# A change to a kernel

A Trainium2 kernel in Tile. Each change is traced through the code before it is run; then its result is given, and at the end why.

## The inputs

From the reference program:

~~~python
D_MODEL = 1024
BATCH = 1
SEQ = 2048
DEPTH = 2
N_A_LAYERS = DEPTH // 2
N_B_LAYERS = DEPTH - N_A_LAYERS
SSM_EXPAND = 2
D_INNER = SSM_EXPAND * D_MODEL
SSM_HEAD_DIM = 64
SSM_HEADS = D_INNER // SSM_HEAD_DIM
SSM_GROUPS = 4
SSM_STATE = 128
CONV_WIDTH = 4
CHUNK = 256
CONV_DIM = D_INNER + 2 * SSM_GROUPS * SSM_STATE
SSM_IN_DIM = D_INNER + CONV_DIM + SSM_HEADS
MLA_HEADS = 16
QK_NOPE = 64
QK_ROPE = 32
V_HEAD = 64
Q_LORA = 384
KV_LORA = 256
ROPE_BASE = 10000.0
Q_BLOCK = 128
MLA_IN_DIM = Q_LORA + MLA_HEADS * V_HEAD
EPS = 1e-6
kernel_name = "yoco_mamba2_mla_hybrid"
~~~

The reference program's inputs, by name, type and shape:

~~~text
x: float32 [1, 2048, 1024]
positions: int32 [1, 2048]
g_pre: float32 [2, 1024]
ssm_w_in: float32 [1, 1024, 5152]
ssm_conv_w: float32 [1, 4, 3072]
ssm_conv_b: float32 [1, 3072]
ssm_dt_bias: float32 [1, 32]
ssm_A_log: float32 [1, 32]
ssm_D: float32 [1, 32]
ssm_g_out: float32 [1, 2048]
ssm_w_out: float32 [1, 2048, 1024]
kv_g_in: float32 [1024]
kv_w_down: float32 [1024, 288]
kv_g_latent: float32 [256]
kv_w_up: float32 [256, 2048]
mla_w_in: float32 [1, 1024, 1408]
mla_g_q: float32 [1, 384]
mla_w_uq: float32 [1, 384, 1536]
mla_w_out: float32 [1, 1024, 1024]
g_final: float32 [1024]
~~~

## The kernel

This version passes the check below. Parts that the changes do not touch are left out, as marked.

~~~python
from contextlib import ExitStack
from itertools import zip_longest
import numpy as np
import concourse.bass as bass
import concourse.tile as tile
from concourse import mybir
from concourse._compat import with_exitstack
F32 = mybir.dt.float32
F32R = mybir.dt.float32r
BF16 = mybir.dt.bfloat16
F16 = mybir.dt.float16
I32 = mybir.dt.int32
AF = mybir.ActivationFunctionType
ALU = mybir.AluOpType
AX = mybir.AxisListType
PSUM = bass.MemoryType.PSUM
DRAM = bass.MemoryType.DRAM
P = 128
T = 2048
D = 1024
DI = 2048
G = 4
H = 32
NH = 16
EPS = 1e-6
TB = 512
NB = T // TB
KD = D // P
NEG = -1.0e30
WRAW = 3
# ... lines 31 to 50 stand in the diff
INV = [
    1.0, 0.5623413324356079, 0.3162277638912201, 0.17782793939113617,
    0.10000000149011612, 0.05623413249850273, 0.03162277489900589, 0.017782794311642647,
    0.009999999776482582, 0.005623413249850273, 0.003162277629598975, 0.0017782794311642647,
    0.0010000000474974513, 0.000562341301701963, 0.0003162277571391314, 0.00017782794020604342,
]
PACKED = (("ident", P), ("triu", P), ("mask", P), ("g0", KD), ("go", 16), ("cw", 96), ("cb", 24),
          ("g1", KD), ("gk", KD), ("gkl", 2), ("gqs", 3), ("inv", 1),
          ("dtb", H), ("ea", H), ("Dsk", H))
PACK = sum(n for _, n in PACKED)
C1, C2, C3 = 6.28125, 1.93500518798828125e-3, 3.01991598196e-7
class Net:
    def __init__(self, tc, a):
        self.tc, self.nc, self.a = tc, tc.nc, a
        self.n = 0
        self.raws, self.turn = ["y", "Xd"], False
    def name(self, s):
        self.n += 1
        return f"{s}_{self.n}"
    def t(self, pool, tag, shape, dt=F32, bufs=None):
        return pool.tile(shape, dt, name=self.name(tag), tag=tag, bufs=bufs)
    def mm3(self, out, l_hi, l_lo, r_hi, r_lo, start, stop):
        mm = self.nc.tensor.matmul
        mm(out, l_hi, r_hi, start=start, stop=False)
        mm(out, l_hi, r_lo, start=False, stop=False)
        mm(out, l_lo, r_hi, start=False, stop=stop)
    def sweep(self, nk, banks, weights, product, evacuate):
        ni, w = len(banks), {}
        order = [(k, i) for i in range(ni) for k in (0, 1)]
        order += [(k, i) for k in range(2, nk - 2) for i in range(ni)]
        order += [(k, i) for i in range(ni) for k in (nk - 2, nk - 1)]
        for n, (k, i) in enumerate(order):
            if k not in w:
                w[k] = weights(k)
            product(banks[i], k, i, w[k], k == 0, k == nk - 1)
            if k == nk - 1:
                evacuate(banks[i], i)
            if n % ni == ni - 1:
                yield
    def split(self, hi, lo, src, scale=None):
        nc = self.nc
        if scale is None:
            nc.scalar.activation(hi, src, AF.Copy)
            nc.vector.tensor_tensor(lo, src, hi.bitcast(F32), ALU.subtract)
        else:
            nc.scalar.activation(hi, src, AF.Copy, scale=scale)
            nc.vector.scalar_tensor_tensor(lo, src, scale, hi.bitcast(F32), ALU.mult, ALU.subtract)
    def pair16(self, hi, lo, src, scale=1.0):
        self.nc.scalar.activation(hi, src, AF.Copy, scale=scale)
        self.nc.vector.scalar_tensor_tensor(lo, src, scale, hi, ALU.mult, ALU.subtract)
    def raw(self, late):
        if not late:
            return self.t(self.wp, "wraw", [P, TB], bufs=WRAW)
        self.raws = self.raws[::-1]
        return self.t(self.sp, self.raws[0], [P, TB], bufs=2)
    def wunit(self, src, n, scale=None, late=False):
        with self.tc.high_priority(AHEAD):
            raw = self.raw(late)
            self.nc.sync.dma_start(raw[:, :n], src)
            if late:
                self.turn = not self.turn
                w = [self.t(self.sp, f"st{2 * self.turn + i}", [P, TB], F32R, bufs=1) for i in range(2)]
# ... lines 113 to 119 left out
        ps = self.t(self.pp, "tr", [P, TB], bufs=4)
# ... lines 121 to 131 left out
    def w_in(self, kind, g, k):
# ... lines 133 to 135 left out
        c0 = (2 - kind) * DI + g * 512
        return w[:, c0:c0 + 512]
    def scan(self, g, kinds, place, hold=False):
        nc = self.nc
        ss = self.t(self.sm, "ss", [P, 3, 4], bufs=2)
        for kind in kinds:
            per = 4 if kind == 0 else 2
            for i in range(KD // per):
                x = place(kind)
                n = D // per
                for j in range(per):
# ... lines 147 to 149 left out
                    if hold:
                        self.held[kind, g, per * i + j] = d
                junk = self.t(self.sp, "yt", [P, D], BF16, bufs=2)
                nc.scalar.activation(junk, x, AF.Square, accum_out=ss[:, kind, i:i + 1])
                yield
            if kind == 0:
                nc.vector.tensor_tensor(ss[:, 0, 0:1], ss[:, 0, 0:1], ss[:, 0, 1:2], ALU.add)
            else:
                nc.vector.tensor_reduce(ss[:, kind, 0:1], ss[:, kind, :], AX.X, ALU.add)
        lo, hi = kinds[0], kinds[-1] + 1
        self.powers(ss[:, lo:hi, 0], hi - lo, self.up[:, g, lo:hi], self.down[:, g, lo:hi])
        nc.vector.tensor_scalar(self.down[:, g, lo:hi], self.down[:, g, lo:hi], self.xdown, None, ALU.mult)
        if hi == 3:
            nc.vector.tensor_scalar(self.half[:, g:g + 1], self.down[:, g, 2:3], 0.5, None, ALU.mult)
        yield
    def wpair(self, b, kind, g, k, w):
        if k in w:
            return w.pop(k)
        nc, n = self.nc, 256 if kind == 0 else 512
        with self.tc.high_priority(AHEAD):
            u = self.t(self.wp, "wsp", [P, 2, 2, n], F16, bufs=WSP)
            d = self.wi_d[kind][g, k // 2]
            if b == 0:
                for j in range(2):
                    raw = self.held.pop((kind, g, k + j), None)
                    if raw is None:
# ... lines 176 to 178 left out
                    self.pair16(u[:, j, 0], u[:, j, 1], raw, self.up[:, g, kind:kind + 1])
# ... lines 180 to 184 left out
    def rsqrt(self, pool, ms, n):
        v = self.nc.vector
        x = self.t(pool, "rsx", [P, 4])[:, :n]
        v.tensor_scalar(x, ms, EPS, None, ALU.add)
# ... lines 189 to 191 left out
        v.tensor_scalar(y.bitcast(I32), b, -1, 0x5F3759DF, ALU.mult, ALU.add)
        for _ in range(3):
# ... lines 194 to 198 left out
            v.scalar_tensor_tensor(y2, q, 1.5, y, ALU.add, ALU.mult)
            y = y2
        return y
    def rows_rms(self, tiles, junk, width):
        nc = self.nc
        ms = self.t(self.sm, "ms", [P, 4])
        for i, (x, j) in enumerate(zip(tiles, junk)):
            nc.scalar.activation(j, x, AF.Square, scale=float(width) ** -0.5,
                                 accum_out=ms[:, i:i + 1])
        return self.rsqrt(self.sm, ms[:, :len(tiles)], len(tiles))
    def transposed(self, tiles, k, tag="tr"):
        ps = self.t(self.pp, tag, [P, TB], bufs=4)
        for i, x in enumerate(tiles):
            self.nc.tensor.transpose(ps[:, i * P:(i + 1) * P], x[:, k * P:(k + 1) * P], self.ident)
        return ps
    def constants(self, cp):
        nc, a = self.nc, self.a
# ... lines 216 to 221 stand in the diff
            at += n
    def layer_constants(self, cp):
        nc, a = self.nc, self.a
        nc.sync.dma_start(self.pack, a["c_pack"])
        wdt = self.t(self.wp, "wraw", [P, TB], bufs=WRAW)[:, :KD * H]
        nc.sync.dma_start(wdt.rearrange("p (k c) -> p k c", k=KD),
                          a["ssm_w_in"][:, DI + 3072:].rearrange("(k p) c -> p k c", p=P))
        self.ones_r = cp.tile([P, P], F32R, name="ones")
        self.ones = self.ones_r.bitcast(F32)
        nc.vector.memset(self.ones, 1.0)
        self.halo = cp.tile([P, 24, 3], F32, name="halo")
        nc.vector.memset(self.halo, 0.0)
# ... lines 234 to 239 stand in the diff
        self.xdown = cp.tile([P, 1], F32, name="xdown")
        self.dtdown = cp.tile([P, 1], F32, name="dtdown")
        ss = self.t(self.sm, "ss", [P, 3, 4], bufs=2)[:, 0, :2]
        junk = self.t(self.sp, "yt", [P, D], BF16, bufs=2)
        nc.scalar.activation(junk[:, :KD], self.g0, AF.Square, accum_out=ss[:, 0:1])
        nc.scalar.activation(junk[:, :KD * H], wdt, AF.Square, accum_out=ss[:, 1:2])
        up, down = (self.t(self.sm, n, [P, 2], bufs=1) for n in ("up0", "down0"))
        self.powers(ss, 2, up, down)
        nc.vector.tensor_scalar(self.xdown, down[:, 0:1], 32.0, None, ALU.mult)
        nc.vector.tensor_scalar(self.dtdown, down[:, 1:2], self.xdown, None, ALU.mult)
        nc.vector.tensor_scalar(self.g0, self.g0, up[:, 0:1], 1.0 / 32, ALU.mult, ALU.mult)
        self.pair16(self.wdt[:, :, 0], self.wdt[:, :, 1], wdt.rearrange("p (k c) -> p k c", k=KD), up[:, 1:2])
        nc.vector.tensor_scalar(self.cw, self.cw, 0.5, None, ALU.mult)
        nc.vector.tensor_scalar(self.cb, self.cb, 0.5, None, ALU.mult)
        nc.vector.tensor_scalar(self.gqs, self.gqs, 96.0 ** -0.5, None, ALU.mult)
# ... lines 255 to 260 stand in the diff
            early = ExitStack()
            self.hh = early.enter_context(tc.tile_pool(name="hh", bufs=8, side="right"))
            self.wp = ctx.enter_context(tc.tile_pool(name="wp", bufs=4))
            self.sp = ctx.enter_context(tc.tile_pool(name="sp", bufs=2))
            cp = ctx.enter_context(tc.tile_pool(name="fc", bufs=1))
            self.fd = ctx.enter_context(tc.tile_pool(name="fd", bufs=2, space=DRAM))
            self.mamba(cp)
            self.mla(early)
    def mamba(self, cp):
        nc = self.nc
        self.state = [None] * G
        self.xn, self.xT, self.dtv, self.conv, self.sz, self.yT, self.rr, self.hs = {}, {}, {}, {}, {}, {}, {}, {}
        items = [(b, g) for b in range(NB) for g in range(G)]
        self.load_x(0, self.a["x"][0:TB])
        self.layer_constants(cp)
        self.held = {}
        first = [self.t(self.sp, "big", [P, D], bufs=2) for _ in range(2)]
        first += [self.t(self.hh, "hs", [P, D], bufs=4) for _ in range(4)]
        first += [self.t(self.sp, "yT", [P, D], bufs=4) for _ in range(4)]
        def later(kind):
            return self.t(self.hh, "hx", [P, D], bufs=4)
        def together(*parts):
            for group in zip_longest(*parts):
                yield
        hold = self.scan(0, (0,), lambda kind: first.pop(0), True)
        rest = self.scan(0, (1, 2), lambda kind: first.pop(0), True)
        ahead = self.scan(1, (0, 1, 2), later)
        for part in (hold, self.prep(0, self.g0), rest, self.steps(0), together(self.xbc(0, 0), ahead),
                     together(self.zgate(0, 0), ahead)):
            for _ in part:
                pass
        for n, (b, g) in enumerate(items):
            parts, total = [], 0
            if n:
                parts.append(self.outp(*items[n - 1]))
                total += 8
            if n + 1 < len(items):
                parts += [self.xbc(*items[n + 1]), self.zgate(*items[n + 1])]
                total += 24
            else:
                parts.append(self.mla_gate(0, 0))
                total += 8
            if b == 0 and g < 2:
                parts.append(self.scan(g + 2, (0, 1, 2), later))
                total += 11
            if g == G - 2 and b + 1 < NB:
                self.load_x(b + 1, self.a["x"][(b + 1) * TB:(b + 2) * TB])
                parts += [self.prep(b + 1, self.g0), self.steps(b + 1)]
                total += 3
            elif g == G - 2:
                self.load_x(NB, self.h_d[0:TB])
                parts += [self.prep(NB), self.value_scale()]
                total += 6
            scan, done, step = self.ssd(b, g), 0, 0
            for part in parts:
                for _ in part:
                    step += 1
                    while done * total < 20 * step and done < 20:
                        next(scan, None)
                        done += 1
            for _ in scan:
                pass
        self.tail = self.outp(*items[-1])
    def value_scale(self):
        nc, v = self.nc, self.nc.vector
        for n in range(2):
            cs = slice(1024 + n * 512, 1536 + n * 512)
            raw = [self.t(self.wp, "wraw", [P, TB], bufs=WRAW) for _ in range(2)]
# ... lines 329 to 331 left out
                nc.scalar.activation(u[:, k], raw[k], AF.Abs, scale=self.gkl[:, k:k + 1])
            yield
            ps = self.t(self.pp, "tr", [P, TB], bufs=4)
            for k in range(2):
                nc.tensor.matmul(ps, self.ones_r, u[:, k], start=k == 0, stop=k == 1)
            x = self.t(self.sp, "cacc", [P, TB], bufs=2)
            v.tensor_scalar(x, ps, TINY, None, ALU.max)
            e = self.t(self.sp, "craw", [P, TB], I32, bufs=3)
            v.tensor_scalar(e, x.bitcast(I32), 23, None, ALU.logical_shift_right)
            f = self.t(self.sp, "cacc", [P, TB], I32, bufs=2)
            v.tensor_scalar(f, e, -1, 264, ALU.mult, ALU.add)
            v.tensor_scalar(f, f, 23, None, ALU.logical_shift_left)
            v.tensor_scalar(e, e, -25, None, ALU.add)
            v.tensor_scalar(e, e, 23, None, ALU.logical_shift_left)
            nc.sync.dma_start(self.us_d[n * 512:(n + 1) * 512], e[0:1, :].bitcast(F32))
            for k in range(2):
                nc.gpsimd.tensor_tensor(raw[k], raw[k], f.bitcast(F32), ALU.mult)
                nc.sync.dma_start(self.wv_d[k * P:(k + 1) * P, n * 512:(n + 1) * 512], raw[k])
            yield
    def load_x(self, b, src, tag="hx"):
        nc = self.nc
        self.xn[b] = xs = [self.t(self.hh, tag, [P, D], bufs=4) for _ in range(4)]
        for i in range(4):
            nc.sync.dma_start(xs[i], src[i * P:(i + 1) * P, :])
        r = self.rows_rms(xs, [self.t(self.sp, "yt", [P, D], BF16, bufs=2) for _ in xs], D)
        parts = 4 if b == 0 else 1
        for c in range(parts):
            for i, x in enumerate(xs):
                v = x[:, c * D // parts:(c + 1) * D // parts]
                if parts > 1 and i == 3:
                    nc.scalar.activation(v, v, AF.Copy, scale=r[:, i:i + 1])
                else:
                    nc.vector.tensor_scalar(v, v, r[:, i:i + 1], None, ALU.mult)
    def prep(self, b, gain=None, tag="tr", each=4):
        xs = self.xn.pop(b)
        self.xT[b] = []
        for k in range(KD):
            ps = self.transposed(xs, k, tag)
            if gain is None:
                u = self.t(self.xq, "xT", [P, 2, TB], F32R, bufs=8)
                self.split(u[:, 0, :], u[:, 1, :], ps)
            else:
                u = self.t(self.xq, "xT", [P, 2, TB], F16, bufs=8)
                self.pair16(u[:, 0, :], u[:, 1, :], ps, gain[:, k:k + 1])
            self.xT[b].append(u)
            if k % each == each - 1:
                yield
    def xbc(self, b, g):
        nc, xT = self.nc, self.xT[b]
        outs = []
        for kind, chans, tag, bufs in ((0, [16 + g, 20 + g], "BC", 4), (1, [4 * g + j for j in range(4)], "xs", 8)):
            banks, made = [self.t(self.pp, "mm", [P, TB], bufs=4) for _ in chans], {}
            def weights(k):
                return self.wpair(b, kind, g, k, made)
            def product(bank, k, i, w, start, stop):
                s = slice(i * P, (i + 1) * P)
                self.mm3(bank, w[0][:, s], w[1][:, s], xT[k][:, 0, :], xT[k][:, 1, :], start, stop)
            def evacuate(bank, i):
# ... lines 390 to 392 left out
                nc.scalar.activation(raw[:, 3:], bank, AF.Copy, scale=self.down[:, g, kind:kind + 1])
                nc.gpsimd.tensor_copy(self.halo[:, ch, :], raw[:, TB:TB + 3])
                acc = self.t(self.sp, "cacc", [P, TB], bufs=2)
                wk = [self.cw[:, 4 * ch + k:4 * ch + k + 1] for k in range(4)]
                nc.scalar.activation(acc, raw[:, 0:TB], AF.Identity, scale=wk[0], bias=self.cb[:, ch:ch + 1])
                for k in range(1, 4):
                    nc.vector.scalar_tensor_tensor(acc, raw[:, k:k + TB], wk[k], acc, ALU.mult, ALU.add)
                o = self.t(self.sp, tag, [P, TB], bufs=bufs)
                nc.scalar.activation(o, acc, AF.Tanh)
                nc.vector.scalar_tensor_tensor(o, o, 1.0, acc, ALU.add, ALU.mult)
                outs.append(o)
            yield from self.sweep(KD, banks, weights, product, evacuate)
        self.conv[b, g] = outs
    def zgate(self, b, g):
        nc, xT = self.nc, self.xT[b]
        banks, out, made = [self.t(self.pp, "mm", [P, TB], bufs=4) for _ in range(4)], [], {}
        def weights(k):
            return self.wpair(b, 2, g, k, made)
        def product(bank, k, i, w, start, stop):
            s = slice(i * P, (i + 1) * P)
# ... lines 413 to 420 left out
    def outp(self, b, g):
# ... lines 422 to 427 left out
        for n in range(2):
            banks = [self.t(self.pp, "mm", [P, TB], bufs=4) for _ in range(4)]
# ... lines 430 to 450 left out
    def steps(self, b):
        nc, v, xT = self.nc, self.nc.vector, self.xT[b]
        ps = self.t(self.pp, "tr", [P, TB], bufs=4)
# ... lines 454 to 460 left out
        ps = self.t(self.pp, "tr", [P, TB], bufs=4)
# ... lines 462 to 464 left out
        both = ps[:, 0:8 * H].rearrange("p (c n h) -> p c n h", c=4, n=2)
# ... lines 466 to 475 left out
        nc.scalar.activation(e, e, AF.Exp, scale=-1.0)
# ... lines 477 to 488 left out
        ps = self.t(self.pp, "tr", [P, TB], bufs=4)
# ... lines 490 to 494 left out
        nc.scalar.activation(ecum, cum, AF.Exp, scale=-1.0)
        nc.scalar.activation(dec, ps[:, P:2 * P], AF.Exp, scale=-1.0)
        v.tensor_tensor(wend, ps[:, P:2 * P], cum, ALU.subtract)
        nc.scalar.activation(wend, wend, AF.Exp, scale=-1.0)
# ... lines 499 to 504 left out
    def ssd(self, b, g):
# ... lines 506 to 521 left out
        for c in range(4):
            s = slice(c * P, (c + 1) * P)
            h0 = c * H + g * 8
            def heads(x):
                return x[:, h0:h0 + 8].unsqueeze(2).to_broadcast([P, 8, 64])
            first = b == 0 and c == 0
            last = b == NB - 1 and c == 3
# ... lines 529 to 571 left out
            if not last:
                pst = self.t(self.pp, "tr", [P, TB], bufs=4)
                self.mm3(pst, Bt[:, 0], Bt[:, 1], Xp[:, 0], Xp[:, 1], True, True)
                if first:
                    st = self.state[g] = self.t(self.sp, f"st{g}", [P, TB], bufs=1)
                    v.tensor_copy(st, pst)
                else:
                    st = self.state[g]
# ... lines 580 to 603 left out
        bufs = {"big": 2, "yT": 4}.get(tag, 1)
        return self.t(self.sp, tag, [P, 2, TB], dt, bufs=bufs)
    def mla(self, early):
# ... lines 607 to 610 left out
        for b in range(NB):
            last = b == NB - 1
# ... lines 613 to 616 left out
            kv = self.mla_kv_down(b, tables)
# ... lines 618 to 677 left out
    def token_gemm(self, xT, w, width, tag):
        banks = [self.t(self.pp, tag, [P, TB], bufs=4) for _ in range(4)]
# ... lines 680 to 704 left out
    def mla_kv_down(self, b, tables):
        nc, a = self.nc, self.a
        banks = self.token_gemm(
# ... lines 708 to 720 left out
    def mla_cq(self, b):
        w_in = self.a["mla_w_in"]
        banks = self.token_gemm(
            self.xT[NB + b],
            lambda k: self.wunit(w_in[k * P:(k + 1) * P, 0:384], 384, self.g1[:, k:k + 1]), 384, "tr")
        nrm, _ = self.latent(banks, 384, 384)
# ... lines 727 to 731 left out
    def mla_gate(self, b, n):
        nc, v, xT, t0, c0 = self.nc, self.nc.vector, self.xT[NB + b], b * TB, 384 + n * 512
        banks = [self.t(self.pp, "mm" if n == 0 else "tr", [P, TB], bufs=4) for _ in range(4)]
        def weights(k):
            return self.wunit(self.a["mla_w_in"][k * P:(k + 1) * P, c0:c0 + 512], 512, self.g1[:, k:k + 1], b + n > 0)
        def product(bank, k, i, w, start, stop):
            s = slice(i * P, (i + 1) * P)
            self.mm3(bank, w[0][:, s], w[1][:, s], xT[k][:, 0, :], xT[k][:, 1, :], start, stop)
        def evacuate(bank, i):
            sz = self.t(self.sp, "xs", [P, TB], bufs=8)
            nc.scalar.activation(sz, bank, AF.Tanh, scale=0.5)
            v.scalar_tensor_tensor(sz, sz, 1.0, bank, ALU.add, ALU.mult)
            r0 = n * 512 + i * P
            (nc.sync if b == NB - 1 else nc.gpsimd).dma_start(self.gate_d[r0:r0 + P, t0:t0 + TB], sz)
        yield from self.sweep(KD, banks, weights, product, evacuate)
    def mla_up(self, b, tables):
        nc, a, cT, t0 = self.nc, self.a, self.cT, b * TB
        def bank(tag):
            return self.t(self.pp, tag, [P, TB], bufs=4)
        def chan(xT, u, i, tag):
            ps, s = bank(tag), slice(i * P, (i + 1) * P)
            for k, x in enumerate(xT):
                self.mm3(ps, u[k][0][:, s], u[k][1][:, s], x[0], x[1], k == 0, k == len(xT) - 1)
# ... lines 755 to 759 left out
        def groups():
            for n in UPS:
                if n < 4:
                    w, c = (a["kv_w_up"], n * 512) if n < 2 else (self.wv_d, (n - 2) * 512)
                    yield n, [self.wunit(w[k * P:(k + 1) * P, c:c + 512], 512) for k in range(2)]
                else:
                    c = (n - 4) * 512
                    yield n, [self.wunit(a["mla_w_uq"][k * P:(k + 1) * P, c:c + 512], 512) for k in range(3)]
        todo = groups()
        ahead = next(todo)
        while ahead:
            (n, w), ahead = ahead, next(todo, None)
            qT = self.qT
            for i in range(2 if n == 6 else 4):
                r0 = n % 2 * 512 + i * P
                if n < 2:
                    out(chan(cT, w, i, "tr"), self.kn_d[r0:r0 + P])
                elif n < 4:
                    ps, s = bank("tr"), slice(i * P, (i + 1) * P)
                    for k in range(2):
                        self.mm3(ps, cT[k][0][:, s], cT[k][1][:, s], *w[k], k == 0, k == 1)
                    u = self.ev(F16).rearrange("p a b -> p (a b)")
                    uv = u.rearrange("p (h s d) -> p h s d", h=8, s=2)
                    self.pair16(uv[:, :, 0, :], uv[:, :, 1, :], ps.rearrange("p (h d) -> p h d", h=8))
                    c0 = (n - 2) * 1024
                    nc.gpsimd.dma_start(self.v_d[t0 + i * P:t0 + (i + 1) * P, c0:c0 + 1024], u)
                elif n < 6:
                    out(chan(qT, w, i, "mm"), self.qn_d[r0:r0 + P])
                else:
                    self.rope(chan(qT, w, i, "mm"), chan(qT, w, i + 2, "mm"), *tables, self.q1_d[i * P:(i + 1) * P],
                              self.q2_d[i * P:(i + 1) * P], P, t0)
                yield
    def open_heads(self):
        self.tail = ExitStack()
# ... lines 794 to 821 stand in the diff
        self.wraw.append(raw)
    def attention(self):
        with ExitStack() as ctx:
# ... lines 825 to 951 stand in the diff
            sp = ctx.enter_context(self.tc.tile_pool(name="bsp", bufs=2, reuse_waits="tile"))
            self.sp = sp
            us = self.t(self.sm, "us", [P, KD])
            nc.sync.dma_start(us, self.us_d.rearrange("(k p) -> p k", p=P))
            W = []
            def weights(k):
                if 2 <= k < 6:
                    W.append(self.t(self.wo, "W", [P, 2, 2, TB], F32R, bufs=4))
                elif k % 2 == 0:
                    pair = self.t(hp, "K", [P, 2, 2, 2, TB], F32R, bufs=2)
                    W.extend((pair[:, 0], pair[:, 1]))
                hi, lo = W[k][:, :, 0], W[k][:, :, 1]
                nc.scalar.activation(hi, self.wraw[k], AF.Copy)
                nc.gpsimd.tensor_tensor(lo, self.wraw[k], hi.bitcast(F32), ALU.subtract)
                if k + 4 < KD:
                    self.load_wo(k + 4)
            def gated(b, k):
                early = b == 0 and k < 2
                ts, rows = slice(b * TB, (b + 1) * TB), slice(k * P, (k + 1) * P)
                if early:
                    s = self.t(self.xq, "xT", [P, 2, TB], bufs=8)
                    o, gt, rb = s[:, 0], s[:, 1], self.t(self.xq, "xT", [P, TB], bufs=8)
# ... lines 974 to 976 left out
                nc.sync.dma_start(o, self.o_d[rows, ts])
                nc.sync.dma_start(gt, self.gate_d[rows, ts])
                for j in range(2):
                    nc.sync.dma_start(rb[j * 64:(j + 1) * 64], self.ri_d[2 * k + j, ts].partition_broadcast(64))
                v.tensor_tensor(gt, gt, rb, ALU.mult)
                v.scalar_tensor_tensor(o, o, us[:, k:k + 1], gt, ALU.mult, ALU.mult)
                u = self.t(self.xq, "xT", [P, 2, TB], F32R, bufs=8) if early else \
# ... lines 984 to 986 left out
            def bank(n):
                return self.t(self.pp, ("mm", "tr")[n], [P, TB], bufs=4)
            def products(ps, u, k, i, n):
                s = slice(i * P, (i + 1) * P)
                self.mm3(ps, u[:, 0, s], u[:, 1, s], W[k][:, n, 0], W[k][:, n, 1], k == 0, k == KD - 1)
            def residual(h, ps, n):
                hv = h[:, n * 512:(n + 1) * 512]
                v.tensor_tensor(hv, hv, ps, ALU.add)
            def final(b, tiles, at):
                r = self.rows_rms(tiles, [self.t(sp, "junk", [P, D], BF16, bufs=2) for _ in tiles], D)
                for i, h in enumerate(tiles):
                    r0 = b * TB + (at + i) * P
                    v.scalar_tensor_tensor(h, h, r[:, i:i + 1], gf, ALU.mult, ALU.mult)
                    nc.sync.dma_start(a["out"][r0:r0 + P, :], h)
            def rows(b):
                hs = [self.t(sp, "h", [P, D], bufs=5) for _ in range(4)]
# ... lines 1003 to 1006 left out
            banks = {(n, i): bank(n) for n in range(2) for i in range(4)}
            for k in range(KD):
                weights(k)
                u = gated(0, k)
                for n in range(2):
                    for i in range(4):
                        products(banks[n, i], u, k, i, n)
# ... lines 1014 to 1017 left out
            for b in range(1, NB):
                oT = []
                for n in range(2):
                    for i in range(4):
                        residual(hs[i], banks[n, i], n)
# ... lines 1023 to 1028 left out
                if b < NB - 1:
                    for n in range(2):
                        for i in range(4):
                            banks[n, i] = bank(n)
                        for k in range(KD):
                            for i in range(4):
                                products(banks[n, i], oT[k], k, i, n)
            for i, h in enumerate(hs):
                ms = self.t(sp, "ms", [P, 2], bufs=2)
                for n in range(2):
# ... lines 1039 to 1042 left out
                    nc.scalar.activation(self.t(sp, "junk", [P, D], BF16, bufs=2)[:, :512], hv, AF.Square,
                                         scale=float(D) ** -0.5, accum_out=ms[:, n:n + 1])
                    if n == 0:
                        v.tensor_tensor(hv, hv, gf[:, :512], ALU.mult)
                v.tensor_tensor(ms[:, 0:1], ms[:, 0:1], ms[:, 1:2], ALU.add)
                r = self.rsqrt(self.sm, ms[:, 0:1], 1)
                lo, hi, r0 = h[:, :512], h[:, 512:], (NB - 1) * TB + i * P
                nc.scalar.activation(lo, lo, AF.Copy, scale=r)
                nc.sync.dma_start(a["out"][r0:r0 + P, :512], lo)
                v.scalar_tensor_tensor(hi, hi, r, gf[:, 512:], ALU.mult, ALU.mult)
                nc.sync.dma_start(a["out"][r0:r0 + P, 512:], hi)
    def run(self):
        tc = self.tc
# ... lines 1056 to 1062 stand in the diff
            self.gate_d = dp.tile([D, T], F32, name="gate_d")
            self.o_d = dp.tile([D, T], F32, name="o_d")
            self.ri_d = dp.tile([NH, T], F32, name="ri_d")
            self.qn_d = dp.tile([1024, 2, T], F32, name="qn_d")
# ... lines 1067 to 1082 stand in the diff
           mla_w_uq, mla_w_out, g_final):
    def cols(v):
        return np.asarray(v).reshape(-1, P).T
    i = np.arange(P)
    up = np.asarray(kv_w_up).reshape(256, NH, 2, 64)
    uq = np.asarray(mla_w_uq)[0].reshape(384, NH, 96)
    pack = {
        "ident": np.eye(P, dtype=np.float32),
        "triu": (i[:, None] <= i[None, :]).astype(np.float32),
        "mask": np.where(i[:, None] >= i[None, :], 0.0, NEG).astype(np.float32),
        "inv": np.tile(np.array(INV, np.float32), P // 16)[:, None],
        "g0": cols(g_pre[0]), "g1": cols(g_pre[1]), "go": cols(ssm_g_out[0]),
        "cw": np.asarray(ssm_conv_w)[0].reshape(4, 24, P).transpose(2, 1, 0).reshape(P, 96),
        "cb": cols(ssm_conv_b[0]), "gk": cols(kv_g_in), "gkl": cols(kv_g_latent), "gqs": cols(mla_g_q[0]),
# ... lines 1097 to 1099 left out
    out = {
        "x": np.asarray(x)[0], "positions": np.asarray(positions)[0],
        "c_pack": np.concatenate([pack[k] for k, _ in PACKED], axis=1),
# ... lines 1103 to 1111 left out
def kernel(**inputs):
    import concourse.bacc as bacc
    from concourse.bass_utils import run_bass_kernel_spmd
# ... lines 1115 to 1119 left out
    aps["out"] = nc.dram_tensor("out_0_dram", (T, D), F32, kind="ExternalOutput").ap()
# ... lines 1121 to 1123 left out
    return r.results[0]["out_0_dram"].reshape(1, T, D)
~~~

## The check

Each version is built for the chip and then run in the instruction-level simulator with its race detector on. The run must end, and the outputs must be finite and agree with the reference within bounds. A version can fail by a data race, a semaphore race, a deadlock, NaN or inf, wrong values, a read of memory that it has not written, or a refusal by the build. The simulator fills memory that was never written with NaN and refuses most reads of bytes that still belong to an earlier tile. Tile gives a tile its slot at its first write; tiles of one tag take their slots in the order in which the code first writes them, while other ready work may be reordered; a deadlock over slots is found when the kernel is built. The race detector takes semaphore waits and drains, with what follows from them, as order. Queue order serves between TensorE's matmuls and transposes, except in the row-tile case below; on another engine it does not order a compute instruction's write after an earlier compute instruction's read, whatever the distance. It also counts as data races, when nothing orders them, two engines on one PSUM bank and 32-partition quadrant, reads included; two matmuls from different row tiles of one tiling mode into one bank and quadrant; and two Pool instructions in which different Q7 cores both read or both write the same 16 partitions, the cores being counted from each operand's start partition. A wait on an engine's compute instruction covers its earlier compute instructions. Most reads of SBUF or PSUM bytes last written under another tensor's name are refused, padding included.

## Change 1, to the kernel above

~~~diff
--- before.py
+++ after.py
@@ -31,20 +31,14 @@
 WSP = 6
 AHEAD = 10
 UPS = (0, 1, 2, 3, 6, 4, 5)
-NP = 24
 SZ = 4
 EV0 = ['big', 'Xp', 'big', 'Sp', 'wsp']
 EV1 = ['big', 'yT', 'Xp', 'big', 'Sp']
-LAG = 20
+LEAD = 22.0
+LATE = 5
 DEPTH = 2
-CREDIT = (
-    (("VT",), ("TV",), ("VT",), ("TV",)),
-    (("", "VTVT"), ("", "TTVV"), ("", "TTVV"), ("", "TTVV")),
-    (("TT", "", "VVTV"), ("TV", "", "VTTV"), ("TV", "", "TTVV"), ("TTV", "", "TVV")),
-    (("T", "", "", "VVTTVTV"), ("T", "V", "", "VTTVTV"), ("T", "V", "V", "TVTTV"), ("TV", "V", "", "TVTVT")),
-)
+LIFT = 4.1588830833596715
 MAGIC = 12582912.0
-PSCALE = 32768.0
 TINY = 2.0 ** -100
 TWO_PI = 6.283185307179586
 PI_LO = 3.1415925
@@ -216,6 +210,8 @@
         self.pack = cp.tile([P, PACK], F32, name="pack")
         self.idb = cp.tile([P, P], BF16, name="idb")
         self.mk = cp.tile([P, 2 * P], BF16, name="mk")
+        self.mkT = cp.tile([P, 2 * P], BF16, name="mkT")
+        self.two = cp.tile([P, 1], F32, name="two")
         at = 0
         for name, n in PACKED:
             setattr(self, name, self.pack[:, at:at + n])
@@ -234,6 +230,8 @@
         self.halfpi = cp.tile([P, 1], F32, name="halfpi")
         nc.vector.memset(self.halfpi, TWO_PI / 4)
         nc.vector.memset(self.mk[:, P:], NEG)
+        nc.vector.memset(self.mkT[:, :P], NEG)
+        nc.vector.memset(self.two, 2.0)
         self.wdt = cp.tile([P, KD, 2, H], F16, name="wdt")
         self.up, self.down = (cp.tile([P, G, 3], F32, name=n) for n in ("up", "down"))
         self.half = cp.tile([P, G], F32, name="half")
@@ -255,6 +253,11 @@
         nc.scalar.activation(self.ea, self.ea, AF.Exp)
         nc.vector.tensor_copy(self.idb, self.ident)
         nc.vector.tensor_copy(self.mk[:, 0:P], self.mask)
+        nc.vector.tensor_scalar(self.mkT[:, P:], self.triu, 1.0, -NEG, ALU.subtract, ALU.mult)
+        nc.sync.dma_start(self.kr_d[32, 0].rearrange("(p c) -> p c", c=P), self.ones[0:T // P, :])
+        zero = self.t(self.sp, "yt", [T // P, P], bufs=2)
+        nc.vector.memset(zero, 0.0)
+        nc.sync.dma_start(self.kr_d[32, 1].rearrange("(p c) -> p c", c=P), zero)
     def layers(self):
         with ExitStack() as ctx:
             tc = self.tc
@@ -794,28 +797,30 @@
         self.hp = self.tail.enter_context(
             self.tc.tile_pool(name="hp", bufs=2, side="right", reuse_waits="tile"))
         self.keys, self.vals, self.quer = {}, {}, {}
-        self.load_k(0, 0, NB - 1)
+        self.load_k(0, 0, NB - 1, self.nc.gpsimd)
     def load_vq(self):
-        self.load_k(0, NB - 1, NB)
-        self.load_q(0, 0)
-        self.load_v(0)
-        for n in range(1, NB):
-            self.load_q(0, n)
-    def load_k(self, h, lo, hi):
-        nc, ts = self.nc, slice(lo * TB, hi * TB)
+        queue = self.nc.gpsimd
+        self.load_k(0, NB - 1, NB, queue)
+        self.load_q(0, 0, queue)
+        self.load_v(0, queue)
+        self.load_q(0, 1, queue)
+    def load_k(self, h, lo, hi, queue):
+        ts = slice(lo * TB, hi * TB)
         if lo == 0:
-            self.keys[h] = self.t(self.hp, "K", [96, 2, T], F32R, bufs=2)
-        nc.gpsimd.dma_start(self.keys[h][0:64, :, ts], self.kn_d[h * 64:(h + 1) * 64, :, ts])
-        nc.gpsimd.dma_start(self.keys[h][64:96, :, ts], self.kr_d[:, :, ts])
-    def load_v(self, h):
+            self.keys[h] = self.t(self.hp, "K", [97, 2, T], F32R, bufs=2)
+        K = self.keys[h].bitcast(F32)
+        queue.dma_start(K[0:64, :, ts], self.kn_d[h * 64:(h + 1) * 64, :, ts])
+        queue.dma_start(K[64:97, :, ts], self.kr_d[:, :, ts])
+    def load_v(self, h, queue):
         V = self.vals[h] = self.t(self.xq, "xT", [P, T // P, P], F16, bufs=8)
-        self.nc.gpsimd.dma_start(V, self.v_d[:, h * P:(h + 1) * P].rearrange("(k p) d -> p k d", p=P))
-    def load_q(self, h, n):
-        nc, ts = self.nc, slice(n * TB, (n + 1) * TB)
-        Q = self.quer[h, n] = self.t(self.xq, "xT", [96, 2, TB], F32R, bufs=8)
-        nc.gpsimd.dma_start(Q[0:64], self.qn_d[h * 64:(h + 1) * 64, :, ts])
-        nc.gpsimd.dma_start(Q[64:80], self.q1_d[h * 16:(h + 1) * 16, :, ts])
-        nc.gpsimd.dma_start(Q[80:96], self.q2_d[h * 16:(h + 1) * 16, :, ts])
+        queue.dma_start(V, self.v_d[:, h * P:(h + 1) * P].rearrange("(k p) d -> p k d", p=P))
+    def load_q(self, h, n, queue=None):
+        queue, ts = queue or self.nc.sync, slice(n * TB, (n + 1) * TB)
+        Q = self.quer[h, n] = self.t(self.xq, "xT", [97, 2, TB], F32R, bufs=8)
+        Q = Q.bitcast(F32)
+        queue.dma_start(Q[0:64], self.qn_d[h * 64:(h + 1) * 64, :, ts])
+        queue.dma_start(Q[64:80], self.q1_d[h * 16:(h + 1) * 16, :, ts])
+        queue.dma_start(Q[80:96], self.q2_d[h * 16:(h + 1) * 16, :, ts])
     def load_wo(self, k):
         raw = self.t(self.wo, "wr", [P, 2, TB], bufs=4)
         self.nc.sync.dma_start(raw.rearrange("p n c -> p (n c)"), self.a["mla_w_out"][k * P:(k + 1) * P, :])
@@ -825,127 +830,155 @@
             self.wo = self.tail.enter_context(self.tc.tile_pool(name="wo", bufs=1, side="right", reuse_waits="tile"))
             self.wraw = []
             sp = ctx.enter_context(self.tc.tile_pool(name="asp", bufs=2, reuse_waits="tile"))
+            ap = ctx.enter_context(self.tc.tile_pool(name="ap", bufs=2, space=PSUM, reuse_waits="tile"))
             with self.tc.manual_schedule(engines={mybir.EngineType.PE}):
-                self.heads(sp)
-    def heads(self, sp):
-        nc, v = self.nc, self.nc.vector
-        begun = []
+                self.heads(ap, sp)
+    def heads(self, ap, sp):
+        nc, v, gp = self.nc, self.nc.vector, self.nc.gpsimd
+        mm, act = nc.tensor.matmul, nc.scalar.activation
         keys, vals, quer = self.keys, self.vals, self.quer
-        def cuts(kv):
-            out, at = [], 0
-            while at < kv:
-                w = min(TB, kv - at)
-                if kv - at == TB + P:
-                    w = 384
-                out.append((at, max(w, 256)))
-                at += w
-            return out
-        def scores(h, qb, st):
-            if h + 1 < NH:
-                if qb == 2:
-                    self.load_k(h + 1, 0, NB)
-                    self.load_v(h + 1)
-                self.load_q(h + 1, qb)
-            Q, K = quer.pop((h, qb)), keys[h]
-            late = []
+        jobs = [(h, qb) for h in range(NH) for qb in range(NB)]
+        size = [4 * qb + 2.5 for qb in range(NB)]
+        recip = {}
+        def chunks(qb, j):
+            kv = qb * TB + (j + 1) * P
+            n = 1 if kv <= TB else 2 if kv <= 2 * TB else 4
+            return n, max(kv // n, 256)
+        def tops(h, qb):
+            steps = sum(max(chunks(qb, j)[0] // 2, 1) for j in range(4))
+            Q, K = quer[h, qb], keys[h]
+            mx = self.t(sp, "mx", [P, 2, 4], bufs=3)
+            if qb in (1, 2):
+                self.load_q(h, qb + 1)
+            elif qb == 3 and h + 1 < NH:
+                self.load_q(h + 1, 0)
+            done = 0
             for j in range(4):
                 qs = slice(j * P, (j + 1) * P)
-                parts = cuts(qb * TB + (j + 1) * P)
-                nb = len(parts)
-                mx = self.t(sp, "mx", [P, 4], bufs=4)
-                banks = []
-                for n, (c0, w) in enumerate(parts):
-                    if late:
-                        late.pop(0)()
-                    begun.append(0)
-                    s = self.t(self.pp, "tr" if len(begun) <= 18 and len(begun) % 2 == 1 else "mm", [P, TB], bufs=4)
-                    ks = slice(c0, c0 + w)
-                    self.mm3(s[:, :w], Q[:, 0, qs], Q[:, 1, qs], K[:, 0, ks], K[:, 1, ks], True, n < nb - 1)
-                    if n == nb - 1:
-                        if qb == j == 0:
-                            nc.tensor.matmul(s[:, 0:w], self.idb, self.mk, start=False, stop=True)
-                        else:
-                            nc.tensor.matmul(s[:, w - P:w], self.idb, self.mk[:, 0:P], start=False, stop=True)
-                    v.tensor_reduce(mx[:, n:n + 1], s[:, :w], AX.X, ALU.max)
-                    banks.append((s, w))
-                    yield CREDIT[qb][j][n]
-                nm = self.t(sp, "nm", [P, 1], bufs=4)
-                v.tensor_reduce(nm, mx[:, :nb], AX.X, ALU.max, negate=True)
-                p = {}
-                sm = self.t(sp, "sm", [P, 4], bufs=4)
-                st["P"].append(p)
-                def exp(n, j=j, nb=nb, parts=parts, banks=banks, nm=nm, p=p, sm=sm):
-                    s, w = banks[n]
-                    x = self.t(sp, "Pr", [P, TB], bufs=NP)
-                    nc.scalar.activation(x[:, :w], s[:, :w], AF.Exp, bias=nm, accum_out=sm[:, n:n + 1])
-                    for c in range(0, w, P):
-                        p[(parts[n][0] + c) // P] = x[:, c:c + P]
-                    if n == nb - 1:
-                        v.tensor_reduce(sums[h][:, 4 * qb + j:4 * qb + j + 1], sm[:, :nb], AX.X, ALU.add)
-                late += [lambda n=n, f=exp: f(n) for n in range(nb)]
-            for f in late:
-                f()
-        def turn(h, qb, kb, st):
-            jj = max(kb - 4 * qb, 0)
-            pt = self.t(self.pp, "tr", [P, TB], bufs=4)
-            for j in range(jj, 4):
-                nc.tensor.transpose(pt[:, j * P:(j + 1) * P], st["P"][j][kb], self.ident)
-            c = slice(jj * P, TB)
-            u = self.t(sp, "PTs", [P, 2, TB], F16, bufs=5)
-            self.pair16(u[:, 0, c], u[:, 1, c], pt[:, c], PSCALE)
-            return u[:, :, c], c
-        def values(h, qb, kb, st, u, c):
-            if kb == 0:
-                st["O"] = self.t(self.pp, "tr", [P, TB], bufs=4)
-            nk = 4 * qb + 4
-            nc.tensor.matmul(st["O"][:, c], vals[h][:, kb, :], u[:, 0], start=kb == 0, stop=False)
-            nc.tensor.matmul(st["O"][:, c], vals[h][:, kb, :], u[:, 1], start=False, stop=kb == nk - 1)
-            if kb == nk - 1:
-                finish(h, qb, st)
-        def finish(h, qb, st):
-            o = self.t(sp, "Os", [P, TB], bufs=3)
-            nc.scalar.activation(o, st["O"], AF.Copy)
-            od = self.o_d[h * 64:(h + 1) * 64, qb * TB:(qb + 1) * TB]
-            store = nc.sync.dma_start(od, o[0:64, :])
-            if h == NH - 3:
-                with self.tc.issue_after(store.ins):
-                    self.load_wo(qb)
-            nc.gpsimd.dma_start(od, o[64:128, :], accum_op=ALU.add)
+                n, w = chunks(qb, j)
+                both = min(n, 2)
+                for m in range(max(n // 2, 1)):
+                    s = self.t(ap, "M", [P, 2, TB], bufs=1)
+                    for i in range(both):
+                        c0, last = (2 * m + i) * w, 2 * m + i == n - 1
+                        mm(s[:, i, :w], Q[0:96, 0, qs], K[0:96, 0, c0:c0 + w], start=True, stop=not last)
+                        if last and qb == j == 0:
+                            mm(s[:, i, :w], self.idb, self.mk, start=False, stop=True)
+                        elif last:
+                            mm(s[:, i, w - P:w], self.idb, self.mk[:, 0:P], start=False, stop=True)
+                    if both == 2:
+                        v.tensor_reduce(mx[:, m, j:j + 1], s[:, :, :w], AX.XY, ALU.max)
+                    else:
+                        v.tensor_reduce(mx[:, m, j:j + 1], s[:, 0, :w], AX.X, ALU.max)
+                    done += 1
+                    if qb == 3 and done == 5 and h + 1 < NH:
+                        self.load_q(h + 1, 1)
+                    if done == steps:
+                        if n == 4:
+                            v.tensor_tensor(mx[:, 0], mx[:, 0], mx[:, 1], ALU.max)
+                        nm, hl = self.t(sp, "nm", [P, 4], bufs=3), self.t(sp, "hl", [P, 2, 4], F32R, bufs=3)
+                        gp.tensor_scalar(nm, mx[:, 0], -1.0, LIFT, ALU.mult, ALU.add)
+                        gp.tensor_copy(hl[:, 0], nm)
+                        gp.tensor_tensor(hl[:, 1], nm, hl[:, 0].bitcast(F32), ALU.subtract)
+                        d = self.nm_d[h, qb]
+                        nc.sync.dma_start(d.rearrange("a j p -> p a j"), hl.bitcast(F32))
+                        nc.sync.dma_start(Q[96:97].bitcast(F32), d.rearrange("a j p -> (a j p)").rearrange("(o a t) -> o a t", o=1, a=2))
+                    yield size[qb] / steps
+        def probs(h, qb, m, st):
+            Q, K = quer[h, qb], keys[h]
+            s = self.t(ap, "S", [P, 2, TB], bufs=2)
+            x = self.t(sp, "x" if m else "x0", [P, 2, TB], bufs=4 if m else 2)
+            u = self.t(sp, "PTs", [P, 2, 2, TB], F16, bufs=5)
+            cols = []
+            for i in range(2):
+                kb = 2 * m + i
+                jj = kb - 4 * qb
+                c0 = max(jj, 0) * P
+                w0 = min(c0, 2 * P)
+                ks = slice(kb * P, (kb + 1) * P)
+                self.mm3(s[:, i, w0:], K[:, 0, ks], K[:, 1, ks], Q[:, 0, w0:], Q[:, 1, w0:], True, jj < 0)
+                if jj == 3:
+                    mm(s[:, i, w0:], self.idb, self.mkT, start=False, stop=True)
+                elif jj >= 0:
+                    mm(s[:, i, c0:c0 + P], self.idb, self.mkT[:, P:], start=False, stop=True)
+                cols.append(slice(c0, TB))
+            if m == 2 * qb:
+                parts = [(slice(i, i + 1), cols[i]) for i in range(2)]
+            else:
+                parts = [(slice(0, 2), slice(2 * P, TB) if m > 2 * qb else slice(0, TB))]
+            for i, c in parts:
+                act(x[:, i, c], s[:, i, c], AF.Exp)
+                act(u[:, 0, i, c], s[:, i, c], AF.Exp)
+                v.tensor_tensor(u[:, 1, i, c], x[:, i, c], u[:, 0, i, c], ALU.subtract)
+            if m == 0:
+                st["sum"] = x[:, 0]
+            for i in range(0 if m else 1, 2):
+                c = cols[i]
+                gp.tensor_tensor(st["sum"][:, c], st["sum"][:, c], x[:, i, c], ALU.add)
+            if m == 2 * qb + 1:
+                quer.pop((h, qb))
+            return u, cols
+        def values(h, qb, m, st, u, cols):
+            if m == 0:
+                st["O"] = self.t(ap, "O", [P, TB], bufs=2)
+            last = 2 * qb + 1
+            for i, c in enumerate(cols):
+                V = vals[h][:, 2 * m + i, :]
+                mm(st["O"][:, c], V, u[:, 0, i, c], start=m + i == 0, stop=False)
+                mm(st["O"][:, c], V, u[:, 1, i, c], start=False, stop=m == last and i == 1)
+            if m == last:
+                o = self.t(sp, "Os", [P, TB], bufs=3)
+                act(o, st["O"], AF.Copy)
+                od = self.o_d[h * 64:(h + 1) * 64, qb * TB:(qb + 1) * TB]
+                store = nc.sync.dma_start(od, o[0:64, :])
+                if h == NH - 3:
+                    with self.tc.issue_after(store.ins):
+                        self.load_wo(qb)
+                gp.dma_start(od, o[64:128, :], accum_op=ALU.add)
+                late.append([LATE, h, qb, st["sum"]])
+        def total(h, qb, acc):
+            ps = self.t(ap, "M", [P, 2, TB], bufs=1)
+            for j in range(4):
+                mm(ps[:, 0, j:j + 1], acc[:, j * P:(j + 1) * P], self.two, start=True, stop=True)
+            if qb == 0:
+                recip[h] = self.t(sp, "ri", [P, 16], bufs=2)
+            v.reciprocal(recip[h][:, 4 * qb:4 * qb + 4], ps[:, 0, 0:4])
             if qb == NB - 1:
-                ri = self.t(sp, "ri", [P, 16], bufs=2)
-                v.reciprocal(ri, sums[h])
-                v.tensor_scalar(ri, ri, 0.5, None, ALU.mult)
-                ps = self.t(self.pp, "tr", [P, TB], bufs=4)
-                nc.tensor.transpose(ps[:16, 0:P], ri, self.ident)
+                ps = self.t(ap, "M", [P, 2, TB], bufs=1)
+                nc.tensor.transpose(ps[:16, 0, 0:P], recip[h], self.ident)
                 r = self.t(sp, "rT", [16, P], bufs=2)
-                nc.scalar.activation(r, ps[:16, 0:P], AF.Copy)
+                act(r, ps[:16, 0, 0:P], AF.Copy)
                 nc.sync.dma_start(self.ri_d[h].rearrange("(j q) -> j q", q=P), r)
-        jobs = [(h, qb) for h in range(NH) for qb in range(NB)]
-        states = [{"P": []} for _ in jobs]
-        sums = {}
         def ahead():
-            for n, (h, qb) in enumerate(jobs):
-                if qb == 0:
-                    sums[h] = self.t(sp, "sum", [P, 16], bufs=3)
-                yield from scores(h, qb, states[n])
-        units = [(h, qb, kb, states[n]) for n, (h, qb) in enumerate(jobs) for kb in range(4 * qb + 4)]
-        held = []
-        def work(what):
-            if what == "T" and units:
-                a = units.pop(0)
-                held.append((a, turn(*a)))
-            elif what == "V" and held and (len(held) > DEPTH or not units):
-                a, (u, c) = held.pop(0)
-                values(*a, u, c)
-        step = 0
-        for credit in ahead():
-            step += 1
-            if step > LAG:
-                for what in credit:
-                    work(what)
-        while units or held:
-            work("T")
-            work("V")
+            for h, qb in jobs:
+                yield from tops(h, qb)
+        lead, at, there = ahead(), 0.0, 0.0
+        held, late = [], []
+        def settle(end=False):
+            if held and (end or len(held) > DEPTH):
+                values(*held.pop(0))
+            for x in late:
+                x[0] -= 1
+            if late and (end or late[0][0] <= 0):
+                total(*late.pop(0)[1:])
+        for h, qb in jobs:
+            if h + 1 < NH and qb == 1:
+                self.load_k(h + 1, 0, NB, nc.sync)
+            if h + 1 < NH and qb == 2:
+                self.load_v(h + 1, nc.sync)
+            st = {}
+            for m in range(2 * qb + 2):
+                while there < at + LEAD:
+                    step = next(lead, None)
+                    if step is None:
+                        break
+                    there += step
+                u, cols = probs(h, qb, m, st)
+                at += size[qb] / (2 * qb + 2)
+                held.append((h, qb, m, st, u, cols))
+                settle()
+        while held or late:
+            settle(True)
     def back(self):
         nc, a, v, hp = self.nc, self.a, self.nc.vector, self.hp
         with ExitStack() as ctx:
@@ -1056,7 +1089,6 @@
         with ExitStack() as whole:
             cp = whole.enter_context(tc.tile_pool(name="const", bufs=1))
             dp = whole.enter_context(tc.tile_pool(name="dram", bufs=1, space=DRAM))
-            self.pp = whole.enter_context(tc.tile_pool(name="pp", bufs=4, space=PSUM))
             self.sm = whole.enter_context(tc.tile_pool(name="sm", bufs=4))
             self.constants(cp)
             self.h_d = dp.tile([T, D], F32, name="h_d")
@@ -1067,16 +1099,19 @@
             self.q1_d = dp.tile([256, 2, T], F32, name="q1_d")
             self.q2_d = dp.tile([256, 2, T], F32, name="q2_d")
             self.kn_d = dp.tile([1024, 2, T], F32, name="kn_d")
-            self.kr_d = dp.tile([32, 2, T], F32, name="kr_d")
+            self.kr_d = dp.tile([33, 2, T], F32, name="kr_d")
+            self.nm_d = dp.tile([NH, NB, 2, 4, P], F32, name="nm_d")
             self.v_d = dp.tile([T, 2048], F16, name="v_d")
             self.wv_d = dp.tile([256, 1024], F32, name="wv_d")
             self.us_d = dp.tile([1024], F32, name="us_d")
             self.wi_d = [dp.tile([G, KD // 2, P, 2, 2, n], F16, name=f"wi{i}_d") for i, n in enumerate((256, 512, 512))]
             self.wo_d = dp.tile([G, 2, 4, P, 2, TB], F32, name="wo_d")
             self.xq = whole.enter_context(tc.tile_pool(name="xq", bufs=8, side="right"))
-            self.layers()
+            with tc.tile_pool(name="pp", bufs=4, space=PSUM) as self.pp:
+                self.layers()
             self.attention()
-            self.back()
+            with tc.tile_pool(name="pq", bufs=4, space=PSUM, reuse_waits="tile") as self.pp:
+                self.back()
             self.tail.close()
 def layout(x, positions, g_pre, ssm_w_in, ssm_conv_w, ssm_conv_b, ssm_dt_bias, ssm_A_log, ssm_D,
            ssm_g_out, ssm_w_out, kv_g_in, kv_w_down, kv_g_latent, kv_w_up, mla_w_in, mla_g_q,
~~~

### Trace

1. The diff, in order.
- Constants: `LEAD`, `LATE`, `LIFT` come; `NP`, `LAG`, `CREDIT`, `PSCALE` go.
- `constants`: `mkT` [128,256] BF16 and `two` [128,1].
- `layer_constants`: memsets of both, `mkT` from `triu`, DRAM row `kr_d[32]` filled with ones and zeros through a "yt" tile.
- Loads: K and Q grow to 97 rows, with bitcast destinations and a chosen queue; Q loads move into `tops`.
- `heads`: PSUM pool `ap` (M, S, O). `tops` finds maxima, `probs` makes transposed scores and exponentials, `values` multiplies, `total` sums. SBUF tags include "x0" (2), "x" (4), "PTs" (5), "mx", "nm", "hl" (3).
- `run`: `pp` closes before attention and `pq` opens for `back`; `kr_d` has 33 rows and `nm_d` is new.

2. Constants and row 96. `self.ones` is set to 1.0 before its first 16 partitions go to `kr_d[32, 0]`: 16 x 128 = 2048 values. `zero` is memset before its own DMA. `K[64:97]` then takes 33 rows, so K row 96 is 1 in the hi half and 0 in the lo half. In `mkT`, the right half is (triu - 1) * 1e30: 0 where k <= q and -1e30 elsewhere. Every new constant has a writer before its readers.

3. PSUM space. M is 1 x 2 banks, S is 2 x 2, O is 2 x 1: 8 banks. `pp` used 4 + 4 and is closed first. In SBUF, "x0", "x", "PTs" and "Os" take 8 + 16 + 20 + 6 = 50 KiB, where the old "Pr", "PTs" and "Os" took 48 + 10 + 6 = 64. Space shrinks.

4. Shapes in `tops`. For qb=0, j=0: kv=128, n=1, w=256, and `mk` covers 256 columns. For qb=1: n=2, w=320, 384, 448, 512. For qb=2: n=4, w=288 to 384. For qb=3: w=416 to 512. Each part fits one bank. Within a job n is constant, so `mx[:, 1]` is read only where m=1 wrote it. The Pool trio works on the same partitions throughout and has no PSUM operand.

5. Does `probs` read Q row 96 before it is written? The largest job is 14.5 and `LEAD` is 22, so `there >= at + 22` means the job's last `tops` step, which contains the DMA to `Q[96:97]`, was written earlier. Closed by `while there < at + LEAD`.

6. Does "xT" run out of its 8 slots? The peak comes at the last unit of (h,3): at offset 32.2 the lead stands past 53.5, so (h,3), (h+1,0) to (h+1,3), (h+2,0), V of h and V of h+1 are live: 8. The next load, (h+2,1), comes when `at` exceeds 38.75, at the third unit of (h+1,1); (h,3), (h+1,0) and V of h are finished by then. Eight slots suffice. K has two slots, and h+1 reuses that of h-1, whose reads lie earlier.

7. Diagonal blocks in `probs`. For jj=3, c0=384 and w0=256, and the 256-wide `mkT` sets columns 256 to 383 to -1e30, so their exponential is 0. For m=2*qb the two halves use their own `cols`. No unwritten column is read.

8. How long does "x0" live? `x = self.t(sp, "x" if m else "x0", ..., bufs=4 if m else 2)` gives two slots, one per job, and `st["sum"] = x[:, 0]` keeps the tile until `total`. Timing of `total`: `held` pops when it has more than two entries, so the values of unit u run at settle u+2. There `late.append([LATE, ...])` puts 5, which the same settle lowers to 4; it reaches 0 at u+6. Thus `total` of a job follows its last unit by six.

9. Units are numbered from 1. Head 0: qb=0 units 1-2, qb=1 3-6, qb=2 7-12, qb=3 13-20. Head 1: qb=0 21-22, qb=1 23-26. Totals: (0,0) at 8, (0,1) at 12, (0,2) at 18, (0,3) at 26, (1,0) at 28.
- Third "x0", for (0,2), written at 7: needs the total at 8. Unit 8's S takes unit 6's slot, and the values at settles 7 and 8 are those of units 5 and 6. Nothing before that total depends on unit 7's "x0", so this one can pass if Activation work is reordered.
- (0,3) at 13: total at 12, earlier.
- (1,0) at 21: total of (0,2) at 18, earlier.
- (1,1) at 23: the slots hold (0,3), freed at 26, and (1,0), freed at 28. Neither is free.

10. Can PE reach the total at 26 while unit 23's "x0" has no slot? Settle 25 appends unit 25 to [23, 24] and pops unit 23. Its second matmul reads `u[:, 1]`, which Vector makes from `x[:, i, c]`, the very "x0" without a slot. S also blocks: unit 25 needs unit 23's S slot, which `act(x[:, i, c], s[:, i, c], AF.Exp)` must read first. `with self.tc.manual_schedule(engines={mybir.EngineType.PE})` keeps PE in written order, so both instructions precede the total's matmul. The cycle is: x0 of (1,1) waits for total(0,3); that total follows values of unit 23 on PE; those values wait for x0 of (1,1).

11. Scaling, for completeness. `f` is 2^(137-e) and `us` is 2^(e-152), a product of 2^-15, which the removed `PSCALE` of 32768 offset. `LIFT` multiplies both O and the sum, so it cancels; `two` supplies the former 0.5. The line adding -25 is not in the diff, so the attention term would come out 32768 times too small.

12. Weighing. The slot cycle arises at the second head on every schedule that keeps PE's written order, and is found when the kernel is built. The wrong scale would show only in a completed run. The forecast is a deadlock over the two "x0" slots, with wrong values behind it.

Verdict before the run: it deadlocks (chance of passing: 3 in 100).

### Result

The version deadlocked.

~~~text
DeadlockException: Deadlock detected!
Tile x0_4132_22199 (needed by I-22207, InstActivation from kernel.py::910) is waiting for a slot of tag 'x0' of pool 'asp' (bufs=2); all of that tag's slots are held by x0_4080_21922, x0_4123_22146.
Tile S_4142_22251 (needed by I-22254, InstMatmult from kernel.py::68) is waiting for a slot of tag 'S' of pool 'ap' (bufs=2); all of that tag's slots are held by S_4131_22198, S_4136_22221.
Tile xT_4200_22536 (needed by I-22537, InstDMACopy from kernel.py::821) is waiting for a slot of tag 'xT' of pool 'xq' (bufs=8); all of that tag's slots are held by xT_4027_21661, xT_4036_21714, xT_4065_21841, xT_4083_21939, xT_4116_22112, xT_4141_22247, xT_4153_22311, xT_4182_22438.
Tile K_4247_22792 (needed by I-22793, InstDMACopy from kernel.py::812) is waiting for a slot of tag 'K' of pool 'hp' (bufs=2); all of that tag's slots are held by K_4016_21609, K_4130_22195.
If the tiles on a line above must be live at the same time, raise bufs= for their tag or give some of them another tag.
  line 1156, in kernel: with tile.TileContext(nc) as tc:
~~~

## Trying a fix

Steps 8 to 10 found the message's cycle: `x0_4132_22199` belongs to unit 23, and its two holders are jobs (0,3) and (1,0). The tag needs a third slot. The `S`, `xT` and `K` lines follow from it. Step 11's factor of 32768 is mended in `value_scale`.

~~~diff
--- before.py
+++ after.py
@@ -345,5 +345,5 @@
             v.tensor_scalar(f, e, -1, 264, ALU.mult, ALU.add)
             v.tensor_scalar(f, f, 23, None, ALU.logical_shift_left)
-            v.tensor_scalar(e, e, -25, None, ALU.add)
+            v.tensor_scalar(e, e, -10, None, ALU.add)
             v.tensor_scalar(e, e, 23, None, ALU.logical_shift_left)
             nc.sync.dma_start(self.us_d[n * 512:(n + 1) * 512], e[0:1, :].bitcast(F32))
@@ -888,5 +888,5 @@
             Q, K = quer[h, qb], keys[h]
             s = self.t(ap, "S", [P, 2, TB], bufs=2)
-            x = self.t(sp, "x" if m else "x0", [P, 2, TB], bufs=4 if m else 2)
+            x = self.t(sp, "x" if m else "x0", [P, 2, TB], bufs=4 if m else 3)
             u = self.t(sp, "PTs", [P, 2, 2, TB], F16, bufs=5)
             cols = []
~~~

With three slots, unit 23 takes the one freed by the total at 18, and unit 27 the one freed at 26; no job needs a fourth. The tag grows by 4 KiB to 12, so the listed tags take 54 KiB against the old 64. With -10, `us` becomes 2^(e-137), the inverse of `f`. The remaining risk is a later race or a fault in left-out lines that the deadlock hid. Chance of passing: 80 in 100.

The patched version passed the check.

The run confirms that the build finds no deadlock with three "x0" slots and that the outputs agree; it was not run on a chip. Neither hunk was run alone, so the -10 rests on the arithmetic. The patch cures both faults, adds no order and gives up 4 KiB of SBUF per partition. The scale could also be mended at `self.two`, with 2^-14 for 2.0; a smaller `LATE` would free "x0" sooner.

## Why change 1 failed

The deciding rule is the check's: a tile takes its slot at its first write, and when all of the tag's slots are held, that write waits until an earlier tile of the tag is released. Before the change no exponential tile was kept for the row sums: `accum_out` put them in small tiles, and the "Pr" tiles waited only for their transposes. After it, the first tile of each job is the accumulator and stays live until `total`, which PE runs six units after the job's last. The second rule is numerical: the 2^-15 that `f` times `us` leaves must be offset by a factor on the numerator or the denominator alone. `PSCALE` did that on the numerator; `LIFT` cannot, as it stands in the sum too.

On a chip. The build stops while the instructions are being ordered, so no program exists and nothing reaches a chip.

The trace in hindsight. Steps 8 to 10 hold and decide the case, and their totals at units 8, 12, 18, 26 and 28 recount. Step 9's doubt over the third "x0" is settled, since later "x0" tiles did get slots. Step 6's peak of 8 recounts; the xT line in the message appears only with the units stuck. Step 11's second fault was never run by itself: 2^(137-e) times 2^(e-152) is 2^-15. The patched version lacks it, since -10 makes that product 1.

To carry over. When a change keeps a per-job accumulator alive until a delayed reduction on an engine with fixed order, count how many jobs start between its first write and that reduction, at the shortest jobs, and compare with the tag's `bufs`. A count above `bufs` deadlocks if the fixed order puts work that needs the waiting tile before the reduction that frees a slot, but not by itself: the third "x0", at unit 7, was one over and still got a slot.
